# A change to a kernel

A Trainium2 kernel in raw Bass. Each change is traced through the code before it is run; then its result is given, and at the end why.

## The inputs

From the reference program:

~~~python
D_MODEL = 1024
BATCH = 1
SEQ = 1024
DEPTH = 1
DEC_BATCH = 8
DEC_SEQ = 1
PAST_LEN = 8192
PAGE_SIZE = 128
D_POOL = D_MODEL // 2
D_MLSTM = D_MODEL - D_POOL
POOL_WINDOWS = (2, 4, 8, 16)
POOL_GROUPS = len(POOL_WINDOWS)
POOL_GC = D_POOL // POOL_GROUPS
POOL_BUF = max(POOL_WINDOWS) - 1
NH = 4
DH = D_MLSTM // NH
MLSTM_CHUNK = 64
D_FF = 4 * D_MODEL
IN_DIM = D_POOL + 4 * D_MLSTM + 2 * NH
ALPHA = (2.0 * DEPTH) ** 0.25
BETA = (8.0 * DEPTH) ** -0.25
LN_EPS = 1e-5
kernel_name = "hymba_pool_mlstm_deepnorm_step"
_drawn_inputs = setup_inputs
def setup_inputs(seed: int = 0) -> dict:
    key = jax.random.key(seed)
    ks = jax.random.split(key, 24)
    nrm = jax.random.normal
    f32 = jnp.float32
    x_prompt = nrm(ks[0], (BATCH, SEQ, D_MODEL), f32)
    x_sample = nrm(ks[1], (DEC_BATCH, DEC_SEQ, D_MODEL), f32)
    state_pool = nrm(ks[2], (DEPTH, DEC_BATCH, POOL_BUF, D_POOL), f32)
    state_C = 0.5 * nrm(ks[3], (DEPTH, DEC_BATCH, NH, DH, DH), f32)
    state_n = 0.5 * nrm(ks[4], (DEPTH, DEC_BATCH, NH, DH), f32)
    state_m = nrm(ks[5], (DEPTH, DEC_BATCH, NH), f32)
    w_in = nrm(ks[6], (DEPTH, D_MODEL, IN_DIM), f32) * D_MODEL ** -0.5
    i_bias = 0.1 * nrm(ks[7], (DEPTH, NH), f32)
    f_bias = jnp.broadcast_to(jnp.linspace(3.0, 6.0, NH, dtype=f32), (DEPTH, NH)) + 0.1 * nrm(ks[8], (DEPTH, NH), f32)
    b_gate = jnp.concatenate([i_bias, f_bias], axis=-1)
    w_pool = nrm(ks[9], (DEPTH, POOL_GROUPS, POOL_GC, POOL_GC), f32) * POOL_GC ** -0.5
    pool_scale = 1.0 + 0.02 * nrm(ks[10], (DEPTH, D_POOL), f32)
    w_out = nrm(ks[11], (DEPTH, D_MODEL, D_MODEL), f32) * (D_MODEL ** -0.5) * BETA
    ln1_g = 1.0 + 0.02 * nrm(ks[12], (DEPTH, D_MODEL), f32)
    ln1_b = 0.02 * nrm(ks[13], (DEPTH, D_MODEL), f32)
    w_ff1 = nrm(ks[14], (DEPTH, D_MODEL, D_FF), f32) * D_MODEL ** -0.5
    b_ff1 = 0.02 * nrm(ks[15], (DEPTH, D_FF), f32)
    w_ff2 = nrm(ks[16], (DEPTH, D_FF, D_MODEL), f32) * (D_FF ** -0.5) * BETA
    b_ff2 = 0.02 * nrm(ks[17], (DEPTH, D_MODEL), f32)
    ln2_g = 1.0 + 0.02 * nrm(ks[18], (DEPTH, D_MODEL), f32)
    ln2_b = 0.02 * nrm(ks[19], (DEPTH, D_MODEL), f32)
    return {"x_prompt": x_prompt, "x_sample": x_sample,
            "state_pool": state_pool, "state_C": state_C, "state_n": state_n, "state_m": state_m,
            "w_in": w_in, "b_gate": b_gate, "w_pool": w_pool, "pool_scale": pool_scale,
            "w_out": w_out, "ln1_g": ln1_g, "ln1_b": ln1_b, "w_ff1": w_ff1, "b_ff1": b_ff1,
            "w_ff2": w_ff2, "b_ff2": b_ff2, "ln2_g": ln2_g, "ln2_b": ln2_b}
def setup_inputs(seed=0):
    import zlib
    import numpy as np
    out = dict(_drawn_inputs(seed))
    spreads = {}
    factors = {'pool_scale': 21.752,
     'ln1_g': 2.777,
     'b_ff1': 4.704,
     'b_ff2': 18.593,
     'ln2_g': 8.333,
     'ln2_b': 8.223,
     'ln1_b': 6.832}
    for name, (base, spread) in spreads.items():
        noise = np.random.default_rng([zlib.crc32(name.encode()), seed]).standard_normal(out[name].shape)
        drawn = base * np.exp(spread * noise) if base else spread * noise
        out[name] = jnp.asarray(drawn.astype(out[name].dtype))
    for name, factor in factors.items():
        out[name] = (out[name] * factor).astype(out[name].dtype)
    return out
~~~

## The kernel

This version passes the check below. Parts that the changes do not touch are left out, as marked.

~~~python
from contextlib import ExitStack
import concourse.bass as bass
from concourse import mybir
F32, F32R = mybir.dt.float32, mybir.dt.float32r
ACT = mybir.ActivationFunctionType
ALU = mybir.AluOpType
AX = mybir.AxisListType
P = 128
SEQ, NS = 1024, 8
D = 1024
KC = D // P
NT = SEQ + NS
NBLK = 3
BLK = NT // NBLK
NH, DH = 4, 128
# ... lines 16 to 31 left out
PROJ = [("A", 0), ("B", 0), ("A", 1), ("B", 1), ("A", 2), ("B", 2), ("A", 3), ("B", 3), ("U", 1), ("U", 0)]
U_OUT = 1 + len(PROJ)
# ... lines 34 to 39 left out
def build_layer(nc, a):
    ctx = ExitStack()
    with ctx:
        base = (nc.sbuf_base + 63) // 64 * 64
        R = {}
        def at(name, shape, off, dt=F32):
            size = 4
            for s in shape[1:]:
                size *= s
            R[name] = off + size
            return nc.alloc_sbuf_tensor_at(name, shape, dt, offset=base + off)
        XROW = NT * 4
        o_xh, o_xl, o_r1 = 0, KC * XROW, 2 * KC * XROW
        o_r2 = 3 * KC * XROW
        o_raw = 4 * KC * XROW
# ... lines 55 to 59 left out
        Y = at("y_acc", [P, KC, NT], o_r1)
        RAW = at("w_raw", [P, 2, KC * UW], o_raw)
# ... lines 62 to 68 stand in the diff
        o_fa = o_raw + 2 * SLOT
        SR = [at(f"s_raw{q}", [P, KC, UW], o_raw + SLOT * q) for q in range(2)]
# ... lines 71 to 79 left out
        Z = at("z_acc", [P, 4, 4, HALF], o_r2)
# ... lines 81 to 83 left out
        SPN = at("state_pool_nat", [P, 4 * P], o_r2 + 3 * XROW + 16384)
        CN = at("const_nat", [P, P], o_r2 + 3 * XROW + 16384 + 2048)
# ... lines 86 to 91 left out
        def put(name, shape, dt=F32):
            t = at(name, shape, cur[0], dt)
            cur[0] = (R[name] + 31) // 32 * 32
            return t
        ONES = put("ones", [P, P])
        BC = put("bc_cols", [P, 4, NH, NS])
        COLS = put("gate_cols", [P, NCH, 4, NH])
        SM = put("sample_qkv", [P, 3, NH, NS])
        US = put("u_last", [P, 4, NBUF + NS])
        NO = put("n_out", [P, 36])
        WSUM = put("win_state", [P, 4, NS])
        INV = put("inv_count", [P, 16])
        o_lay = cur[0]
        E = put("decay", [P, 2, P])
        PT = put("probs", [P, 2, P])
        KW = put("k_weighted", [P, 2, P])
        QI = put("q_inter", [P, 2, P])
        HN = put("h_nat", [P, 2, P])
        VA = put("v_aug", [P, 2, DH + 1])
        CA = put("state_ring", [P, 3, DH + 1])
        WP = put("w_pool_sb", [P, 4, P])
        RBH = put("rows_hi", [P, NT], F32R)
        RBL = put("rows_lo", [P, NT], F32R)
# ... lines 115 to 120 stand in the diff
        CST = put("const_T", [P, 92])
# ... lines 122 to 129 stand in the diff
        TU = at("t_out", [P, 2, HALF], o_fa + 2 * XROW + 2 * HALF * 4)
        o_xn = o_fa + 2 * XROW + 4 * HALF * 4
        XN = at("x_nat", [P, 2, D], o_xn)
        RS = at("res_nat", [P, 2, D], o_xn + 8192)
        o_top = [o_r2, o_r2 + 2 * TOP, o_xn]
# ... lines 135 to 145 left out
        B_, S_, T_, D_, N_ = bank[3:8]
        def sem(name):
            return ctx.enter_context(nc.semaphore(name))
# ... lines 149 to 157 left out
        pool_step, smp_kept, wsum_ready = sem("pool_step"), sem("smp_kept"), sem("wsum_ready")
# ... lines 159 to 161 left out
        hn_ready, P_ready, kw_ready, qi_ready = sem("hn_ready"), sem("P_ready"), sem("kw_ready"), sem("qi_ready")
# ... lines 163 to 170 stand in the diff
        cat_hi, cat_lo, heads0_hi = sem("cat_hi"), sem("cat_lo"), sem("heads0_hi")
# ... lines 172 to 230 left out
        def quad(i, m=None):
            ms = slice(4 * (i // 2), 4 * (i // 2) + 4) if m is None else 4 * (i // 2) + m
            return Y[:, ms, HALF * (i % 2):HALF * (i % 2 + 1)]
# ... lines 234 to 236 left out
        for t in range(NOP * len(GROUPS)):
            for m in range(4):
                if t // NOP == 0 and t % NOP in Z_OF:
                    copy_no[t, m] = len(copy_no) + 1
                else:
# ... lines 242 to 247 stand in the diff
        w_out_v = a["w_out"][0].rearrange("(k p) n -> p k n", p=P)
        w1_v = a["w_ff1"][0].rearrange("(k p) n -> p k n", p=P)
        w2_v = a["w_ff2"][0].rearrange("(k p) n -> p k n", p=P)
        hs_v = nc.dram_tensor("h_first", (FG // P, P, NT), F32, kind="Internal").ap().rearrange("c p n -> p c n")
        ops_v = nc.dram_tensor("h_ops", (NOP, NSU, P, HALF), F32, kind="Internal").ap().rearrange("x u p n -> x p u n")
# ... lines 253 to 255 left out
        n0T = CST[:, 60:92].rearrange("p (b h) -> p h b", h=NH)
        pr, sa = slice(0, SEQ), slice(SEQ, NT)
# ... lines 258 to 262 left out
        def outputs_to(u):
            return N_GATE + 6 * u if u < U_OUT else N_PROJ + 2 * (u - U_OUT + 1)
# ... lines 265 to 285 left out
            return (gap % 3, gap // 3) if gap >= 0 else (None, None)
# ... lines 287 to 292 stand in the diff
        @block.sync
        def _(sp):
# ... lines 295 to 300 left out
            for u in range(1, U_OUT):
                kind, j = PROJ[u - 1]
# ... lines 303 to 305 left out
                if kind == "U":
# ... lines 307 to 418 left out
        def norm1(pool, t):
# ... lines 420 to 422 left out
            nc.gpsimd.tensor_scalar(RS[0:n, q, :], RS[0:n, q, :], LNT[0:n, t % 3, 16:17], LNT[0:n, t % 3, 17:18],
                                    ALU.mult, ALU.add).then_inc(ln_norm, 1)
        @block.gpsimd
        def _(pool):
            G = nc.gpsimd
            G.memset(IDN[:, :], 0.0).then_inc(pool_step, 1)
# ... lines 429 to 431 left out
            G.memset(ONES[:, :], 1.0).then_inc(consts, 1)
            sel = TA[:, 0:2 * NH * P].rearrange("p (g h m) -> p g h m", g=2, h=NH)
            G.memset(sel, 0.0).then_inc(pool_step, 1)
# ... lines 435 to 438 left out
            G.tensor_copy(SEL[:, :, :, :], sel).then_inc(consts, 1)
            G.memset(VA[:, :, DH:DH + 1], 1.0).then_inc(consts, 1)
# ... lines 441 to 445 left out
            pool.dma_start(SPN[0:NS * NBUF, :], a["state_pool"][0].rearrange("b r c -> (b r) c")).then_inc(small_in, 16)
# ... lines 447 to 452 left out
            G.memset(RC[:, :], 0.0).then_inc(consts, 1)
            G.memset(TN[0:NH, :], 1.0).then_inc(pool_step, 1)
            pool.wait_ge(pool_step, 4)
            G.memset(TN[0:NH, pr].rearrange("h (c t) -> h c t", t=P)[:, :, 0:1], 0.0).then_inc(consts, 1)
            pool.dma_start(a["pool_s"][0, :, 0:NBUF - 1, :], a["state_pool"][0, :, 1:NBUF, :]).then_inc(outs, 16)
# ... lines 458 to 464 stand in the diff
                                pattern=[[0, 2], [1, P]], channel_multiplier=-1).then_inc(Em_ready, 1)
            def final_state(h):
                pool.wait_ge(C_ready, NCH * (h + 1))
                pool.dma_start(a["C_p"][0, 0, h, :, :], CA[:, NCH % 3, 0:DH]).then_inc(state_out, 16)
# ... lines 469 to 473 left out
            for h in range(NH):
# ... lines 475 to 479 left out
                    keep(h + 1, (2,))
# ... lines 481 to 489 stand in the diff
            pool.wait_ge(nat_read, 2)
# ... lines 491 to 499 stand in the diff
                    if x < len(TILES):
                        if x >= 2:
                            pool.wait_ge(res_done, x - 1)
                        token_dma(pool, XN[0:TILES[x][1], x % 2, :], a["x_prompt"], a["x_sample"], x, True, xn_in[x % 2])
                norm1(pool, t)
            pool.wait_ge(res_done, len(TILES))
            pool.wait_ge(dn_done, 4 * NOP * len(GROUPS))
            for i, name in enumerate(("ln2_g", "ln2_b")):
                pool.dma_start(GB[:, i, :], a[name][0:1, :].to_broadcast([P, D])).then_inc(gb_in, 16)
            pool.wait_ge(gb_in, 32)
            for t, (t0, n) in enumerate(TILES[:8]):
                if t < 6:
                    pool.wait_ge(l2_norm, 2 * t + 2)
                    G.tensor_tensor(OUT[t % 3][0:n, :], OUT[t % 3][0:n, :], GB[0:n, 0, :], ALU.mult).then_inc(l2_pool, 1)
                    pool.wait_ge(l2_pool, t + 1)
                else:
# ... lines 516 to 522 stand in the diff
            A = nc.scalar.activation
            def split_hi(u):
# ... lines 525 to 534 left out
            A(SMALL[:, 3:4], ONES[:, 0:1], ACT.Copy)
# ... lines 536 to 549 left out
            A(CST[:, :], B_[:, 0:92], ACT.Copy).then_inc(stT_read, 1)
            act.wait_ge(stT_ready, 2)
            A(SPT[:, :, :, :].rearrange("p g b r -> p g (b r)"),
              S_[:, :].rearrange("p (g n) -> p g n", g=4)[:, :, 0:NS * NBUF], ACT.Copy).then_inc(stT_read, 1)
            def evac(u, i):
                kind, j = PROJ[u - 1]
# ... lines 556 to 559 left out
                if kind == "U":
                    A(Y[:, UCH[u, f], blk(b)], src, ACT.Copy).then_inc(gemm_read, 1)
                elif kind == "A":
                    if j >= 2 and i == 0:
                        act.wait_ge(smp_kept, 3 * (j - 1))
                    A(QKV[j % 2][:, f, blk(b)], src, ACT.Copy, scale=(DH ** -0.5 if f else 1.0)).then_inc(gemm_read, 1)
                elif f == 0:
                    A(QKV[j % 2][:, 2, blk(b)], src, ACT.Copy).then_inc(gemm_read, 1)
                else:
                    A(Y[:, 4 + j, blk(b)], src, ACT.Sigmoid).then_inc(gemm_read, 1)
# ... lines 570 to 589 left out
            def decay_and_v(p):
# ... lines 591 to 600 left out
                A(VA[:, :, 0:DH], T_[:, 256:512].rearrange("p (i n) -> p i n", i=2), ACT.Copy).then_inc(v_ready, 1)
# ... lines 602 to 621 left out
            def cat_hi_part(b, heads):
                ks = slice(4, 8) if heads else slice(0, 4)
                if heads and b == 1:
                    act.wait_ge(y_ready, NPAIR)
                if heads and b == NBLK - 1:
                    act.wait_ge(smp_y, 1)
                if not heads:
                    act.wait_ge(mixed_read, 10 + b)
                A(XH[:, ks, blk(b)], Y[:, ks, blk(b)], ACT.Copy).then_inc(cat_hi, 1)
            for i, g in enumerate((3, 2, 1, 0)):
                for b in range(NBLK):
                    act.wait_ge(mixed, 3 * i + b + 1)
                    A(Y[:, g, blk(b)], bank[b][:, 0:BLK], ACT.Copy, scale=CST[:, PS + g:PS + g + 1]).then_inc(mixed_read, 1)
# ... lines 635 to 641 left out
            def mix_evac(u, f):
# ... lines 643 to 645 left out
                if f == 0 and j == 0:
                    act.wait_ge(cat_lo, 2 * b + 2)
                A(Y[:, 2 * j + f, blk(b)], bank[n % 3][:, 0:BLK], ACT.Copy).then_inc(gemm_read, 1)
# ... lines 649 to 652 left out
            def x1_T(t):
                t0, n = TILES[t]
                act.wait_ge(nT_ready, t + 1)
                for f in range(KC):
                    A(Y[:, f, t0:t0 + n], (T_, D_)[f // 4][:, P * (f % 4):P * (f % 4) + n], ACT.Identity,
                      scale=CST[:, G1 + f:G1 + f + 1], bias=CST[:, B1 + f:B1 + f + 1]).then_inc(xv_ready, 1)
                act.wait_ge(xv_ready, KC * (t + 1))
                A(XH[:, :, t0:t0 + n], Y[:, :, t0:t0 + n], ACT.Copy).then_inc(x1_hi, 1)
            for u in range(U_OUT, U_FFN):
                b, j = (u - U_OUT) // 4, (u - U_OUT) % 4
                mix_evac(u, 0)
                if u == U_OUT:
# ... lines 665 to 671 stand in the diff
                    ln1_sqrt(3 * (b - 1) + j)
                mix_evac(u, 1)
                if u < U_FFN - 1:
                    split_hi(u + 2)
# ... lines 676 to 682 stand in the diff
                n, c, b = N_OUT + i, i % 4, i // 4
# ... lines 684 to 737 left out
            def w_hi_part(t):
# ... lines 739 to 745 left out
                elif t < 3:
# ... lines 747 to 759 left out
            def last_ln1(i):
# ... lines 761 to 766 stand in the diff
                last_ln1(i)
# ... lines 768 to 770 left out
                elif i == 8:
                    act.wait_ge(t_sum, 3)
                    A(TH[1][:, :, :], TS[1][:, :, :], ACT.Copy).then_inc(t_hi, 1)
                elif i == 9:
                    act.wait_ge(t_sum, 4)
                    A(TH[2][:, :, :], TS[2][:, :, :], ACT.Copy).then_inc(t_hi, 1)
                elif i == 10:
                    s_hi_12(at_unit(0, 0), 0)
                elif i == 11:
# ... lines 780 to 834 left out
        def _(dve):
            V = nc.vector
            stt = V.scalar_tensor_tensor
# ... lines 838 to 873 left out
            for g, w in enumerate(WINDOWS):
                V.tensor_reduce(WSUM[:, g, :], SPT[:, g, :, NBUF - (w - 1):NBUF], AX.X, ALU.add).then_inc(wsum_ready, 1)
# ... lines 876 to 907 left out
            for i, (g, src) in enumerate(((1, last_of_chunk), (1, of_samples), (2, of_samples), (3, of_samples))):
                onehot = IDN[:, 32 * g:32 * g + NH].rearrange("p (h o) -> p h o", o=1).to_broadcast([P, NH, NS])
                ins = V.tensor_tensor(ST[:, i, :, :], src.to_broadcast([P, NH, NS]), onehot, ALU.mult)
            row(ins, ROW_RX)
            def gate_columns():
# ... lines 913 to 918 left out
                V.tensor_copy(BC[:, :, :, :].rearrange("p k h b -> p (k h b)"), N_[:, 0:P]).then_inc(colT_read, 1)
            def gate_h(p):
                h, j, cs = pair(p)
                dve.wait_ge(s_ready, p + 2)
                V.tensor_tensor(Y[:, 4 + h, cs], S_[:, 256:512], Y[:, 4 + h, cs], ALU.mult).then_inc(y_ready, 1)
            def att1(p):
# ... lines 925 to 928 left out
                V.tensor_tensor(QI[:, :, :].rearrange("p i n -> p (i n)"), QKV[h % 2][:, 0, cs], B_[:, 256:512],
                                ALU.mult).then_inc(qi_ready, 1)
                dve.wait_ge(v_ready, p + 1)
                V.tensor_tensor(KW[:, :, :], T_[:, 0:256].rearrange("p (i n) -> p i n", i=2),
                                COLS[:, 2 * j:2 * j + 2, 2, h:h + 1].to_broadcast([P, 2, P]), ALU.mult).then_inc(kw_ready, 1)
                dve.wait_ge(s_ready, p + 1)
                dve.wait_ge(Em_ready, p + 1)
                V.tensor_tensor(PT[:, :, :].rearrange("p i n -> p (i n)"), S_[:, 0:256],
                                E[:, :, :].rearrange("p i n -> p (i n)"), ALU.mult).then_inc(P_ready, 1)
                if p:
                    gate_h(p - 1)
            def att2(p):
                h, j, _ = pair(p)
                dve.wait_ge(dC_ready, p + 1)
                for i in range(2):
# ... lines 944 to 947 left out
                    else:
# ... lines 949 to 951 left out
                        stt(new, old, BC[:, 0, h, c:c + 1], d, ALU.mult, ALU.add).then_inc(C_ready, 1)
            def att3(p):
                h, j, _ = pair(p)
                dve.wait_ge(num_ready, p + 1)
                den = N_[:, 0:258].rearrange("p (i n) -> p i n", i=2)[:, :, DH]
                V.tensor_tensor(SMALL[:, 32:34], den, COLS[:, 2 * j:2 * j + 2, 3, h], ALU.max).then_inc(den_ready, 1)
                dve.wait_ge(den_ready, 2 * p + 1)
                stt(SMALL[:, 34:36], den, -1.0, SMALL[:, 32:34], ALU.mult, ALU.max).then_inc(den_ready, 1)
# ... lines 960 to 967 stand in the diff
                if j == PAIRS - 1:
                    dve.wait_ge(C_ready, NCH * (h + 1))
                    V.tensor_copy(NO[:, 32 + h:33 + h], CA[:, NCH % 3, DH:DH + 1]).then_inc(ncol_ready, 1)
# ... lines 971 to 975 left out
            def window(g, n_out):
                w = WINDOWS[g]
                u = Y[:, g, :]
# ... lines 979 to 981 left out
                V.tensor_tensor(ST[:, 9, 0, :], WSUM[:, g, :], u[:, sa], ALU.add)
                win(V.tensor_tensor(TA[:, 9:8 + SEQ], u[:, 1:SEQ], u[:, 0:SEQ - 1], ALU.add))
                src, dst, d = TA, TB, 2
                while d < w:
                    win(V.tensor_tensor(dst[:, 8:8 + SEQ], src[:, 8:8 + SEQ], src[:, 8 - d:8 - d + SEQ], ALU.add))
                    src, dst, d = dst, src, 2 * d
                win(V.tensor_tensor(TAIL[:, 0:w - 1], src[:, 8:8 + w - 1], INV[:, 0:w - 1], ALU.mult))
                win(V.tensor_tensor(TAIL[:, 0:w - 1], TAIL[:, 0:w - 1], u[:, 0:w - 1], ALU.subtract))
                V.tensor_copy(u[:, 0:w - 1], TAIL[:, 0:w - 1])
                stt(u[:, w - 1:SEQ], src[:, 8 + w - 1:8 + SEQ], 1.0 / w, u[:, w - 1:SEQ], ALU.mult, ALU.subtract)
                stt(u[:, sa], ST[:, 9, 0, :], 1.0 / w, u[:, sa], ALU.mult, ALU.subtract).then_inc(pooled, 1)
            smp_c = [0]
            def step(ins):
# ... lines 995 to 1001 stand in the diff
                    split_lo(u + 1)
# ... lines 1003 to 1005 left out
                    dve.wait_ge(wsum_ready, 4)
# ... lines 1007 to 1014 stand in the diff
                    part, p = gap_pair(u, i)
# ... lines 1016 to 1019 left out
            gate_h(NPAIR - 1)
            def cat_lo_part(b, heads):
                ks = slice(4, 8) if heads else slice(0, 4)
                if heads and b == 0:
                    dve.wait_ge(y_ready, NPAIR)
# ... lines 1025 to 1064 stand in the diff
                V.bn_stats(L[:, 6:12], x1).then_inc(stats, 1)
                dve.wait_ge(stats, 3 * t + 1)
                V.bn_aggr(L[:, 12:14], L[:, 0:12]).then_inc(stats, 1)
                dve.wait_ge(stats, 3 * t + 2)
                V.tensor_scalar(L[:, 14:15], L[:, 13:14], EPS, None, ALU.add).then_inc(stats, 1)
            def scale_and_shift(t, sqrt_done, numbers):
# ... lines 1071 to 1074 left out
                stt(L[:, 17:18], L[:, 12:13], -1.0, L[:, 16:17], ALU.mult, ALU.mult).then_inc(numbers, 1)
            def ln1_a(t):
# ... lines 1077 to 1081 left out
                for half in range(2):
                    cs = slice(512 * half, 512 * (half + 1))
                    last = stt(RS[0:n, q, cs], XN[0:n, q, cs], ALPHA, (B_, S_)[half][0:n, :], ALU.mult, ALU.add)
# ... lines 1085 to 1088 left out
            def ln1_b(t):
                t0, n = TILES[t]
                dve.wait_ge(x1_hi, t + 1)
                V.tensor_tensor(XL[:, :, t0:t0 + n], Y[:, :, t0:t0 + n], XH[:, :, t0:t0 + n].bitcast(F32),
                                ALU.subtract).then_inc(x1_lo, 1)
            def ffn_lo(i):
                s = U_FFN + i
                q = (s + 1) % 2
                dve.wait_ge(hi_done, s + 1)
# ... lines 1098 to 1114 stand in the diff
                    if j >= 2 or b == 2 and j == 0:
                        ln1_b(t - 2 if j else t - 1)
                    if u < U_FFN - 1:
                        split_lo(u + 2)
# ... lines 1119 to 1125 stand in the diff
                S2, S1, S4 = (SS[r][:, x, :].rearrange("p (k n) -> p k n", n=P) for x in range(3))
                V.tensor_tensor(S1, w21, w22, ALU.add).then_inc(s_sum, 1)
# ... lines 1128 to 1151 left out
            def up_unit(j, r, last=False):
# ... lines 1153 to 1158 left out
                V.tensor_tensor(halves(HT[:, 0, 0:HALF]), halves(TMP[:, 0, :]), pair_sum(PC), ALU.add).then_inc(up_added, 1)
# ... lines 1160 to 1170 left out
                V.tensor_tensor(halves(HT[:, 1, HALF:NT]), halves(TMP[:, 0, :]), pair_sum(PA[r]), ALU.add).then_inc(up_added, 1)
# ... lines 1172 to 1178 left out
                V.tensor_tensor(halves(HT[:, 0, HALF:NT]), halves(TMP[:, 1, :]), pair_sum(PD), ALU.add).then_inc(up_added, 1)
# ... lines 1180 to 1196 left out
            def d_sums(g, x):
# ... lines 1198 to 1203 left out
                if x == 1:
# ... lines 1205 to 1208 left out
                    V.tensor_tensor(s1, a21, a22, ALU.add).then_inc(d_sum, 1)
# ... lines 1210 to 1238 left out
            def d_add(t, m):
# ... lines 1240 to 1255 left out
                if g == 0:
                    stt(y, y, ALPHA, pair_sum(PM[m]), ALU.mult, ALU.add).then_inc(dn_added, 1)
                else:
                    V.tensor_tensor(y, y, pair_sum(PM[m]), ALU.add).then_inc(dn_added, 1)
            def combine_first():
                dve.wait_ge(dn_added, add_no[NOP * 3 + 2, 3])
                y11 = quad(0)
                V.tensor_tensor(y11, y11, Z[:, 0, :, :], ALU.add).then_inc(combined, 1)
            def combine_t1():
                dve.wait_ge(dn_added, add_no[NOP * 3 + 3, 3])
                y12, y22 = quad(1), quad(3)
                V.tensor_tensor(y12, y12, Z[:, 1, :, :], ALU.add).then_inc(combined, 1)
                stt(y22, y22, ALPHA, Z[:, 1, :, :], ALU.mult, ALU.add).then_inc(combined, 1)
            def combine_t2():
                dve.wait_ge(dn_added, add_no[NOP * 3 + 4, 3])
                y12 = quad(1)
                V.tensor_tensor(Z[:, 2, :, :], Z[:, 2, :, :], Z[:, 0, :, :], ALU.add).then_inc(combined, 1)
                dve.wait_ge(combined, 4)
                V.tensor_tensor(y12, y12, Z[:, 2, :, :], ALU.add).then_inc(combined, 1)
            def combine_t3(x, m):
                if x == 0:
                    dve.wait_ge(dn_added, add_no[NOP * 3 + 5, 3])
                    V.tensor_tensor(Z[:, 3, :, :], Z[:, 3, :, :], Z[:, 2, :, :], ALU.add).then_inc(combined, 1)
                else:
# ... lines 1280 to 1282 left out
                    V.tensor_tensor(y, y, Z[:, 3, :, :], ALU.add).then_inc(combined, 1)
# ... lines 1284 to 1293 left out
            def add_down(m):
# ... lines 1295 to 1302 left out
                stt(y, z, CST[:, B2 + o:B2 + o + 1], y, ALU.add, ALU.add).then_inc(down_read, 1)
# ... lines 1304 to 1312 left out
            def ln2_gain(t):
                n = TILES[t][1]
                dve.wait_ge(l2_norm, 2 * t + 2)
                V.tensor_tensor(OUT[t % 3][0:n, :], OUT[t % 3][0:n, :], GB[0:n, 0, :], ALU.mult).then_inc(l2_g, 1)
# ... lines 1317 to 1408 left out
            V.tensor_tensor(OUT[2][0:n, :], OUT[2][0:n, :], GB[0:n, 1, :], ALU.add).then_inc(l2_last, 1)
        @block.tensor
        def _(pe):
            def mm(out, lhsT, rhs, start=True, stop=True):
                return nc.tensor.matmul(out, lhsT, rhs, start=start, stop=stop, skip_group_check=True)
            def tr(out, in_):
                n = in_.shape[0]
                return nc.tensor.transpose(out, in_, IDN[0:n, 0:n])
# ... lines 1417 to 1450 left out
            tr(B_[:, 0:92], CN[0:92, :]).then_inc(stT_ready, 1)
# ... lines 1452 to 1487 left out
            def att2(p):
# ... lines 1489 to 1491 left out
                for i in range(2):
                    last = mm(D_[:, 129 * i:129 * (i + 1)], KW[:, i, :], VA[:, i, :])
                last.then_inc(dC_ready, 1)
            def att3(p):
# ... lines 1496 to 1501 left out
                for i in range(2):
                    c = 2 * j + i
                    out = N_[:, 129 * i:129 * (i + 1)]
                    last = mm(out, PT[:, i, :], VA[:, i, :], True, c == 0)
                    if c:
                        last = mm(out, QI[:, i, :], CA[:, c % 3, :], False, True)
# ... lines 1508 to 1518 stand in the diff
                if u == 3:
                    pe.wait_ge(colT_read, 3)
                    pe.wait_ge(consts, 4)
                for i in range(6):
# ... lines 1523 to 1525 left out
                    if u == 2 and i == 1:
                        pe.wait_ge(dve_row, ROW_RX)
                        pe.wait_ge(stT_read, 2)
                        for x in range(2):
                            for c in range(4):
                                last = tr((T_, D_)[x][:, P * c:P * (c + 1)], RC[:, P * (4 * x + c):P * (4 * x + c + 1)])
                            last.then_inc(colT, 1)
                        mm(N_[:, 0:P], ONES[:, :], ST[:, 0:4, :, :].rearrange("p a h b -> p (a h b)")).then_inc(colT, 1)
# ... lines 1534 to 1536 left out
            for i, g in enumerate((3, 2, 1, 0)):
                pe.wait_ge(pooled, i + 1)
                for b in range(NBLK):
                    if i == 0:
                        pe.wait_ge(gemm_read, N_PROJ - 2 + b)
                    else:
                        pe.wait_ge(mixed_read, 3 * (i - 1) + b + 1)
# ... lines 1544 to 1562 stand in the diff
            def norm_T(t):
# ... lines 1564 to 1567 left out
                for f in range(KC):
                    last = tr((T_, D_)[f // 4][:, P * (f % 4):P * (f % 4) + n], RS[0:n, t % 2, P * f:P * (f + 1)])
                last.then_inc(nT_ready, 1)
            for u in range(U_OUT, U_FFN):
                b, j = (u - U_OUT) // 4, (u - U_OUT) % 4
# ... lines 1573 to 1579 stand in the diff
                        pe.wait_ge(mixed_read, 10 + n - N_PROJ)
                    unit_product(u, f, b, n, (4, 5, 6, 7, 0, 1, 2, 3),
                                 operands if j == f == 0 else None).then_inc(gemm_done, 1)
                    if b == 0:
                        if u == U_OUT and f == 0:
                            for g in range(4):
                                last = tr(B_[0:NBUF + NS, P * g:P * (g + 1)], US[:, g, :])
# ... lines 1587 to 1602 stand in the diff
                            norm_T(t - 1)
            mix_T(6)
# ... lines 1605 to 1614 left out
            def product(out, w_hi, w_lo, x_hi_, x_lo_, start, stop):
                for i in range(2):
                    o, ns = out[:, i, 0:HB], slice(HB * i, HB * (i + 1))
                    for k in range(4):
                        mm(o, w_hi(k), x_hi_[:, k, ns], start and k == 0, False)
# ... lines 1620 to 1742 left out
~~~

## The check

Each version is built for the chip and then run in the instruction-level simulator with its race detector on. The run must end, and the outputs must be finite and agree with the reference within bounds. A version can fail by a data race, a semaphore race, a deadlock, NaN or inf, wrong values, a read of memory that it has not written, or a refusal by the build. The simulator fills memory that was never written with NaN and refuses most reads of bytes that still belong to an earlier tile.

## Change 1, to the kernel above

~~~diff
--- before.py
+++ after.py
@@ -62,7 +62,8 @@
         WH = at("w_hi", [P, 2, KC * UW], o_wh, F32R)
         WL = at("w_lo", [P, 2, KC * UW], o_wl, F32R)
         QKV = [at("qkv0", [P, 3, NT], o_r2 + 3 * XROW), at("qkv1", [P, 3, NT], o_r2)]
-        C0 = at("sample_C", [P, NH, NS, DH], o_r2 + 3 * XROW)
+        C0 = at("sample_C", [P, 32, DH], o_r2 + 3 * XROW)
+        PROD = at("state_prod", [P, 16, DH], o_r2)
         TB = at("win_b", [P, 8 + NT], o_r2 + 3 * XROW + 16384)
         TOP = 4 * HALF * 4
         SLOT = 22528
@@ -115,6 +116,8 @@
         SEL = put("select", [P, 2, NH, P], F32R)
         TA = put("win_a", [P, 8 + NT])
         ST = put("sample_tmp", [P, 10, NH, NS])
+        ROWSEL = put("row_of_state", [P, NS, NH])
+        IW = put("state_decay", [P, 8])
         o_end = cur[0] - 256
         LNT = at("ln_stats", [P, 3, 20], o_end)
         IDN = put("identity", [P, P])
@@ -122,8 +125,10 @@
         SMALL = put("small", [P, 64])
         TAIL = SMALL[:, 49:64]
         assert base + cur[0] <= nc.sbuf_usable_end, (base + cur[0], nc.sbuf_usable_end)
-        VM = at("v_masked", [P, 2, 4, P], o_lay)
-        KVN = at("kv_sample_nat", [P, 2, P], o_lay + 4096)
+        SN = at("sample_rows_nat", [P, 3, P], o_lay)
+        QKS = at("state_qk", [P, 2, 32], o_lay + 1536)
+        VS = at("state_v", [P, P], o_lay + 2048)
+        RP = at("state_qC", [P, 2, P], o_lay + 2560)
         HC = at("h_blk", [P, 2, 4, BLK], o_fa + 4096)
         HT = at("h_unit", [P, 2, NT], o_fa)
         TMP = at("up_tmp", [P, 2, HALF], o_fa + 2 * XROW)
@@ -163,8 +168,9 @@
         C_ready, den_ready, r_ready, y_ready = sem("C_ready"), sem("den_ready"), sem("r_ready"), sem("y_ready")
         ncol_ready, state_out = sem("ncol_ready"), sem("state_out")
         c_in, prod_ready, smp_num = sem("c_in"), sem("prod_ready"), sem("smp_num")
+        sn_out, qk_in, vs_in, qC_ready = sem("sn_out"), sem("qk_in"), sem("vs_in"), sem("qC_ready")
         smp, smp_y, smp_n = sem("smp_step"), sem("smp_y"), sem("smp_n")
-        kvs_T, kvs_read, vm_ready, outer_ready = sem("kvs_T"), sem("kvs_read"), sem("vm_ready"), sem("outer_ready")
+        kvs_T, kvs_read = sem("kvs_T"), sem("kvs_read")
         C_new, c_out = sem("C_new"), sem("c_out")
         win_step, pooled, mixed, mixed_read = sem("win_step"), sem("pooled"), sem("mixed"), sem("mixed_read")
         nat_T, nat_read, nat_out, outs = sem("nat_T"), sem("nat_read"), sem("nat_out"), sem("outs")
@@ -242,6 +248,10 @@
                     add_no[t, m] = len(add_no) + 1
         def at_unit(j, r):
             return lambda k, c: j * (2 * k) + (k * r + c)
+        sn_d = nc.dram_tensor("sample_rows_d", (3, NS * NH, DH), F32, kind="Internal").ap()
+        state_v = lambda x, q: x[0].rearrange("b h d e -> (b h) d e")[:, 32 * q:32 * (q + 1), :]
+        def in_rows(plane):
+            return plane.rearrange("p x y -> p (x y)").rearrange("p (b h) -> p h b", h=NH)
         def blk(b):
             return slice(BLK * b, BLK * (b + 1))
         w_in_v = a["w_in"][0].rearrange("(k p) n -> p k n", p=P)
@@ -287,6 +297,7 @@
         UCH = {(9, 0): 3, (9, 1): 2, (10, 0): 1, (10, 1): 0}
         ROW_PAD, ROW_INV, ROW_M, ROW_NEGM, ROW_Z, ROW_A, ROW_W, ROW_LO, ROW_RX = 1, 2, 6, 7, 8, 9, 10, 11, 12
         NPAIR = NH * PAIRS
+        CAT_ORDER = ((1, True), (1, False), (2, False), (2, True))
         LN1_LAST = {1: ((0, 7),), 2: ((1, 6),), 3: ((0, 8),), 4: ((1, 7),), 6: ((1, 8),)}
         L2_BANK = (6, 0, 6, 0, 6, 0, 6, 0, 3)
         LN2_EARLY = {9: 0, 11: 1, 13: 2, 17: 3, 19: 4, 21: 5}
@@ -458,7 +469,8 @@
             def keep(h, js):
                 for j in js:
                     pool.wait_ge(gemm_read, N_GATE + 12 * h + 3 * j + 3)
-                    G.tensor_copy(SM[:, j, h, :], QKV[h % 2][:, j, sa]).then_inc(smp_kept, 1)
+                    G.tensor_copy(in_rows(SM[:, j, :, :])[:, h, :] if j == 1 else SM[:, j, h, :],
+                                  QKV[h % 2][:, j, sa]).then_inc(smp_kept, 1)
             def mask(p):
                 pool.wait_ge(E_ready, 2 * (p + 1))
                 G.affine_select(out=E[:, :, :], in_=E[:, :, :], compare_op=ALU.is_ge, fill=0.0, base=0,
@@ -481,9 +493,16 @@
                 final_state(h)
                 if h == NH - 2:
                     pool.wait_ge(num_ready, PAIRS * (NH - 1))
-                    for s in range(NH):
-                        pool.dma_start(C0[:, s, :, :], a["state_C"][0, :, s, :, :].rearrange("b d e -> d b e"))\
-                            .then_inc(c_in, 16)
+                    for q in range(4):
+                        pool.dma_start(C0[32 * q:32 * (q + 1), :, :], state_v(a["state_C"], q)).then_inc(c_in, 16)
+            pool.wait_ge(kvs_read, 1)
+            pool.dma_start(sn_d.rearrange("c r d -> r c d"), SN[0:32, :, :]).then_inc(sn_out, 16)
+            pool.wait_ge(sn_out, 16)
+            for q in range(4):
+                pool.dma_start(QKS[32 * q:32 * (q + 1), :, :],
+                               sn_d[0:2, :, 32 * q:32 * (q + 1)].rearrange("c r x -> r c x")).then_inc(qk_in, 16)
+            for q in range(4):
+                pool.dma_start(VS[32 * q:32 * (q + 1), :], sn_d[2]).then_inc(vs_in, 16)
             pool.wait_ge(nat_read, 1)
             pool.dma_start(a["pool_p"][0, 0, :, :], UN[0:NBUF, :]).then_inc(nat_out, 16)
             pool.dma_start(a["pool_s"][0, :, NBUF - 1, :], UN[NBUF:NBUF + NS, :]).then_inc(nat_out, 16)
@@ -491,9 +510,11 @@
             for h in range(NH):
                 pool.dma_start(a["n_s"][0, :, h, :], NN[NS * h:NS * (h + 1), :]).then_inc(nat_out, 16)
             pool.dma_start(a["n_p"][0, 0, :, :], NN[32:36, :]).then_inc(nat_out, 16)
-            for h in range(NH):
-                pool.wait_ge(C_new, NS * (h + 1))
-                pool.dma_start(a["C_s"][0, :, h, :, :].rearrange("b d e -> d b e"), C0[:, h, :, :]).then_inc(c_out, 16)
+            for x in range(2):
+                pool.wait_ge(C_new, x + 1)
+                for q in range(4):
+                    pool.dma_start(state_v(a["C_s"], q)[:, 16 * x:16 * (x + 1), :],
+                                   C0[32 * q:32 * (q + 1), 16 * x:16 * (x + 1), :]).then_inc(c_out, 16)
             pool.wait_ge(nat_out, 16 * 7)
             for t in range(len(TILES)):
                 for x in ((0, 1) if t == 0 else (t + 1,)):
@@ -516,7 +537,7 @@
                     pool.wait_ge(l2_g, t - 5)
                 G.tensor_tensor(OUT[t % 3][0:n, :], OUT[t % 3][0:n, :], GB[0:n, 1, :], ALU.add).then_inc(l2_b, 1)
             pool.wait_ge(outs, 16 * 3)
-            pool.wait_ge(c_out, 16 * NH)
+            pool.wait_ge(c_out, 128)
             pool.wait_ge(state_out, 16 * NH)
         @block.scalar
         def _(act):
@@ -665,7 +686,7 @@
                     act.wait_ge(nat_T, 1)
                     A(UN[0:NBUF + NS, :], B_[0:NBUF + NS, :], ACT.Copy).then_inc(nat_read, 1)
                     act.wait_ge(kvs_T, 1)
-                    A(KVN[0:32, :, :], T_[0:32, 0:256].rearrange("p (i n) -> p i n", i=2), ACT.Copy).then_inc(kvs_read, 1)
+                    A(SN[0:32, :, :], T_[0:32, 0:384].rearrange("p (i n) -> p i n", i=3), ACT.Copy).then_inc(kvs_read, 1)
                     act.wait_ge(nat_T, 2)
                     A(NN[0:36, :], D_[0:36, 0:P], ACT.Copy).then_inc(nat_read, 1)
                 if b and j < 3:
@@ -676,7 +697,7 @@
                 else:
                     ffn_hi(1)
                 if b == 0:
-                    cat_hi_part(1 + j // 2, j % 2 == 0)
+                    cat_hi_part(*CAT_ORDER[j])
                 elif j >= 1:
                     x1_T(3 * (b - 1) + j - 1)
             def hidden(i):
@@ -761,6 +782,7 @@
                 for kind, t in LN1_LAST.get(i, ()):
                     (ln1_sqrt, x1_T)[kind](t)
             act.wait_ge(state_out, 16 * NH)
+            act.wait_ge(C_new, 2)
             ln1_sqrt(6)
             for i in range(12):
                 hidden(i)
@@ -960,8 +982,6 @@
                 dve.wait_ge(den_ready, 2 * p + 2)
                 if p:
                     dve.wait_ge(hn_ready, 2 * p)
-                if p >= NPAIR - NH:
-                    V.tensor_copy(ST[:, 7, p - (NPAIR - NH), :], N_[:, 264:264 + NS])
                 if p == NPAIR - NH:
                     V.tensor_copy(ST[:, 5:7, :, :].rearrange("p a h b -> p (a h b)"), N_[:, 300:364])
                 V.reciprocal(SMALL[:, 36:38], SMALL[:, 34:36]).then_inc(r_ready, 1)
@@ -995,7 +1015,7 @@
                 smp_c[0] += 1
                 ins.then_inc(smp, 1)
                 dve.wait_ge(smp, smp_c[0])
-            q_s, k_s, v_s = SM[:, 0, :, :], SM[:, 1, :, :], SM[:, 2, :, :]
+            q_s, k_s, v_s = SM[:, 0, :, :], in_rows(SM[:, 1, :, :]), SM[:, 2, :, :]
             iw_s, dw_s, em_s = BC[:, 1, :, :], BC[:, 2, :, :], BC[:, 3, :, :]
             for u in range(1, U_OUT):
                 if u > 1:
@@ -1007,8 +1027,14 @@
                 if u == 9:
                     dve.wait_ge(smp_kept, 3 * NH)
                     V.tensor_tensor(ST[:, 0, :, :], q_s, k_s, ALU.mult)
-                    step(V.tensor_tensor(ST[:, 2, :, :], q_s, iw_s, ALU.mult))
-                    V.tensor_tensor(ST[:, 1, :, :], n0T, ST[:, 2, :, :], ALU.mult).then_inc(prod_ready, 1)
+                    step(V.tensor_tensor(in_rows(ST[:, 2, :, :]), q_s, iw_s, ALU.mult))
+                    V.tensor_tensor(ST[:, 1, :, :], n0T, in_rows(ST[:, 2, :, :]), ALU.mult).then_inc(prod_ready, 1)
+                    V.tensor_tensor(in_rows(ST[:, 8, :, :]), v_s, dw_s, ALU.mult).then_inc(smp_n, 1)
+                    step(V.tensor_reduce(ROWSEL[:, :, :].rearrange("p b h -> p (b h)"),
+                                         IDN[:, :].rearrange("p (q r) -> p r q", q=4), AX.X, ALU.add))
+                    step(V.tensor_tensor(ST[:, 9, :, :].rearrange("p h b -> p (h b)").rearrange("p (b h) -> p b h", h=NH),
+                                         ROWSEL[:, :, :], iw_s.rearrange("p h b -> p b h"), ALU.mult))
+                    step(V.tensor_reduce(IW[:, 0:1], ST[:, 9:10, :, :].rearrange("p o h b -> p o (h b)"), AX.X, ALU.add))
                     V.memset(TA[:, 0:8], 0.0)
                     win(V.memset(TB[:, 0:8], 0.0))
                 for i in range(6):
@@ -1025,40 +1051,50 @@
                     V.tensor_copy(XH[:, ks, blk(b)], Y[:, ks, blk(b)]).then_inc(heads0_hi, 1)
                     dve.wait_ge(heads0_hi, 1)
                 else:
-                    dve.wait_ge(cat_hi, 2 * b + (0 if heads else 1))
+                    dve.wait_ge(cat_hi, 1 if b == 0 else 2 + CAT_ORDER.index((b, heads)))
                 V.tensor_tensor(XL[:, ks, blk(b)], Y[:, ks, blk(b)], XH[:, ks, blk(b)].bitcast(F32),
                                 ALU.subtract).then_inc(cat_lo, 1)
             s_, nq, num = ST[:, 5, :, :], ST[:, 6, :, :], ST[:, 7, :, :]
             step(V.tensor_tensor(s_, s_, dw_s, ALU.mult))
             V.tensor_tensor(ST[:, 3, :, :], s_, v_s, ALU.mult)
             step(V.tensor_tensor(nq, nq, s_, ALU.add))
-            V.tensor_tensor(num, num, ST[:, 3, :, :], ALU.add)
             step(V.tensor_tensor(ST[:, 4, :, :], nq, em_s, ALU.max))
             cat_lo_part(0, True)
             step(stt(nq, nq, -1.0, ST[:, 4, :, :], ALU.mult, ALU.max))
             step(V.reciprocal(ST[:, 4, :, :], nq))
-            step(V.tensor_tensor(num, num, ST[:, 4, :, :], ALU.mult))
-            V.tensor_tensor(Y[:, 4:8, sa], Y[:, 4:8, sa], num, ALU.mult).then_inc(smp_y, 1)
             V.tensor_tensor(ST[:, 0, :, :], k_s, dw_s, ALU.mult)
-            V.tensor_tensor(ST[:, 8, :, :], v_s, dw_s, ALU.mult).then_inc(smp_n, 1)
             NO_s = NO[:, 0:32].rearrange("p (h b) -> p h b", h=NH)
             step(V.tensor_tensor(NO_s, n0T, iw_s, ALU.mult))
             V.tensor_tensor(NO_s, NO_s, ST[:, 0, :, :], ALU.add).then_inc(smp_n, 1)
+            def state_planes(x):
+                return C0[:, 16 * x:16 * (x + 1), :]
+            def of_planes(c, x):
+                return QKS[:, c, 16 * x:16 * (x + 1)].rearrange("p (x o) -> p x o", o=1).to_broadcast([P, 16, DH])
+            def q_times_C(x):
+                dve.wait_ge(c_in, 64)
+                dve.wait_ge(qk_in, 64)
+                if x:
+                    dve.wait_ge(qC_ready, x)
+                step(V.tensor_tensor(PROD[:, :, :], state_planes(x), of_planes(0, x), ALU.mult))
+                for n in (8, 4, 2):
+                    step(V.tensor_tensor(PROD[:, 0:n, :], PROD[:, 0:n, :], PROD[:, n:2 * n, :], ALU.add))
+                V.tensor_tensor(RP[:, x, :], PROD[:, 0, :], PROD[:, 1, :], ALU.add).then_inc(qC_ready, 1)
+            def sample_heads():
+                dve.wait_ge(smp_num, 1)
+                step(V.tensor_tensor(num, N_[:, 0:32].rearrange("p (b h) -> p h b", h=NH), ST[:, 3, :, :], ALU.add))
+                step(V.tensor_tensor(num, num, ST[:, 4, :, :], ALU.mult))
+                V.tensor_tensor(Y[:, 4:8, sa], Y[:, 4:8, sa], num, ALU.mult).then_inc(smp_y, 1)
+            def new_C(x):
+                dve.wait_ge(vs_in, 64)
+                if x == 0:
+                    dve.wait_ge(qC_ready, 2)
+                else:
+                    dve.wait_ge(C_new, x)
+                step(V.tensor_tensor(PROD[:, :, :], VS[:, :].rearrange("p (o e) -> p o e", o=1).to_broadcast([P, 16, DH]),
+                                     of_planes(1, x), ALU.mult))
+                stt(state_planes(x), state_planes(x), IW[:, 0:1], PROD[:, :, :], ALU.mult, ALU.add).then_inc(C_new, 1)
             cat_lo_part(0, False)
             split_lo(U_OUT + 1)
-            def vmask(i):
-                dve.wait_ge(kvs_read, 1)
-                if i >= 2:
-                    dve.wait_ge(outer_ready, i - 1)
-                V.tensor_tensor(VM[0:32, i % 2, :, :], KVN[0:32, 1:2, :].to_broadcast([32, 4, P]),
-                                IDN[0:32, 4 * i:4 * i + 4].rearrange("p (a o) -> p a o", o=1).to_broadcast([32, 4, P]),
-                                ALU.mult).then_inc(vm_ready, 1)
-            def new_C(i):
-                dve.wait_ge(outer_ready, i + 1)
-                for x in range(4):
-                    h, s = (4 * i + x) // NS, (4 * i + x) % NS
-                    stt(C0[:, h, s, :], C0[:, h, s, :], BC[:, 1, h, s:s + 1], (B_, N_)[i % 2][:, P * x:P * (x + 1)],
-                        ALU.mult, ALU.add).then_inc(C_new, 1)
             def variance(x0, x1, t, stats):
                 L = LNT[0:TILES[t][1], t % 3, :]
                 V.bn_stats(L[:, 0:6], x0)
@@ -1098,17 +1134,20 @@
                 V.tensor_tensor(WL[:, q, :], RAW[:, q, :], WH[:, q, :].bitcast(F32), ALU.subtract).then_inc(lo_done, 1)
             for u in range(U_OUT, U_FFN):
                 b, j = (u - U_OUT) // 4, (u - U_OUT) % 4
-                if u == U_OUT:
-                    vmask(0)
                 if b == 0:
-                    vmask(2 * j + 1)
-                    new_C(2 * j)
                     split_lo(u + 2)
                     if j < 3:
-                        vmask(2 * j + 2)
-                    new_C(2 * j + 1)
-                    cat_lo_part(1 + j // 2, j % 2 == 0)
-                else:
+                        cat_lo_part(*CAT_ORDER[j])
+                    if j in (1, 2):
+                        q_times_C(j - 1)
+                    elif j == 3:
+                        new_C(0)
+                        sample_heads()
+                else:
+                    if b == 1 and j == 0:
+                        cat_lo_part(*CAT_ORDER[3])
+                    elif b == 1 and j == 3:
+                        new_C(1)
                     t = 3 * (b - 1) + j
                     if j < 3:
                         ln1_a(t)
@@ -1119,7 +1158,7 @@
                     else:
                         ffn_lo(1)
             dve.sem_inc(down_read, 3)
-            dve.wait_ge(c_out, 16 * NH)
+            dve.wait_ge(c_out, 128)
             def s_sums(n, r):
                 dve.wait_ge(s_in[r], n(8, 16) if r == 0 else n(8, 8))
                 w11, w12, w21, w22 = (SR[r][:, 4 * (x % 2):4 * (x % 2) + 4, P * (x // 2):P * (x // 2 + 1)] for x in range(4))
@@ -1508,11 +1547,8 @@
                 if p >= NPAIR - NH:
                     s = p - (NPAIR - NH)
                     if s == 0:
-                        pe.wait_ge(c_in, 16 * NH)
                         pe.wait_ge(prod_ready, 1)
-                        mm(N_[:, 300:364], ONES[:, :], ST[:, 0:2, :, :].rearrange("p a h b -> p (a h b)"))
-                    for b in range(NS):
-                        last = mm(N_[:, 264 + b:265 + b], C0[:, s, b, :], ST[:, 2, s, b:b + 1])
+                        last = mm(N_[:, 300:364], ONES[:, :], ST[:, 0:2, :, :].rearrange("p a h b -> p (a h b)"))
                 last.then_inc(num_ready, 1)
             for u in range(1, U_OUT):
                 pe.wait_ge(lo_done, u + 1)
@@ -1544,19 +1580,14 @@
                     mm(bank[b][:, 0:BLK], WP[:, g, :], Y[:, g, blk(b)]).then_inc(mixed, 1)
                 if i == 0:
                     att1(NPAIR)
-            def outer(i):
-                pe.wait_ge(vm_ready, i + 1)
-                if i >= 2:
-                    pe.wait_ge(C_new, 4 * (i - 1))
-                mm((B_, N_)[i % 2][:, :], KVN[0:32, 0, :],
-                   VM[0:32, i % 2, :, :].rearrange("p a n -> p (a n)")).then_inc(outer_ready, 1)
             def mix_T(t):
                 t0, n = TILES[t]
                 pe.wait_ge(gemm_read, N_PROJ + KC * (t // 3 + 1))
                 if t:
                     pe.wait_ge(res_done, t)
                 else:
-                    pe.wait_ge(C_new, 32)
+                    pe.wait_ge(nat_read, 2)
+                    pe.wait_ge(kvs_read, 1)
                 for f in range(KC):
                     last = tr((B_, S_)[f // 4][0:n, P * (f % 4):P * (f % 4 + 1)], Y[:, f, t0:t0 + n])
                 last.then_inc(mixT_ready, 1)
@@ -1573,7 +1604,7 @@
                 pe.wait_ge(lo_done, u + 1)
                 def operands(k, b=b):
                     if k in (0, 4):
-                        pe.wait_ge(cat_lo, 2 * b + (1 if k else 2))
+                        pe.wait_ge(cat_lo, 2 * b + (1 if k and b < 2 else 2))
                 for f in range(2):
                     n = N_PROJ + 2 * (u - U_OUT) + f
                     if n < N_PROJ + 3:
@@ -1587,16 +1618,17 @@
                             last.then_inc(nat_T, 1)
                             pe.wait_ge(smp_n, 2)
                             pe.wait_ge(ncol_ready, NH)
-                            tr(T_[0:32, 0:P], SM[:, 1, :, :].rearrange("p h b -> p (h b)"))
-                            tr(T_[0:32, P:2 * P], ST[:, 8, :, :].rearrange("p h b -> p (h b)")).then_inc(kvs_T, 1)
+                            for x, rows in enumerate((ST[:, 2, :, :], SM[:, 1, :, :], ST[:, 8, :, :])):
+                                last = tr(T_[0:32, P * x:P * (x + 1)], rows.rearrange("p x y -> p (x y)"))
+                            last.then_inc(kvs_T, 1)
                             tr(D_[0:36, 0:P], NO[:, :]).then_inc(nat_T, 1)
-                        else:
-                            pe.wait_ge(nat_read, 1)
-                            outer(2 * j + f - 1)
+                        elif j == 3 and f == 0:
+                            pe.wait_ge(qC_ready, 2)
+                            for x in range(2):
+                                last = mm(N_[:, 0:32], RP[:, x, :], ROWSEL[:, :, :].rearrange("p b h -> p (b h)"), x == 0, x == 1)
+                            last.then_inc(smp_num, 1)
                     else:
                         t = 3 * (b - 1) + j
-                        if b == 1 and j == f == 0:
-                            outer(7)
                         if f == 0 and j < 3:
                             mix_T(t)
                         elif f == 1 and j >= 1:
~~~

### Trace

1. The diff, hunk by hunk.
 - C0 becomes [P, 32, DH] with the same 16384 bytes. PROD (8192 bytes) is placed at o_r2, over QKV[1].
 - ROWSEL (128 bytes) and IW (32 bytes) are put after ST, just before `o_end = cur[0] - 256`.
 - VM and KVN give way to SN, QKS, VS and RP, from o_lay to o_lay+3584.
 - Semaphores sn_out, qk_in, vs_in and qC_ready come; vm_ready and outer_ready go.
 - sn_d, state_v, in_rows and CAT_ORDER are defined.
 - Pool: `keep` stores k in row order, C0 loads in 4 DMAs, a DRAM round trip of the rows is added, and C_s is stored in two halves on C_new 1 and 2.
 - ACT: SN copy from T_[0:32, 0:384], new cat order, `act.wait_ge(C_new, 2)`.
 - DVE: the num copy is removed; u == 9 computes ST[:,8], ROWSEL and IW; q_times_C, sample_heads and new_C are added and placed in the output units; c_out target is 128.
 - PE: the 8 small matmuls per head and `outer` are removed; three transposes and a ROWSEL matmul into N_[:, 0:32] are added; mix_T(0) has new waits.

2. Row layout. `in_rows` maps (h, b) to flat 4b+h. SM plane 1 and ST planes 2 and 8 are written through it, so the transposes give SN row 4b+h. state_v orders rows "(b h)", and QKS[32q+r, c, x] holds element 32q+x of row r, which matches C0[32q+r, x, :]. ROWSEL[p, r] sums IDN over 4 groups, so it is 1 where p % 32 = r. The final `N_[:, 0:32]` is read as "(b h) -> h b". The arithmetic agrees.

3. Do SN, QKS, VS or RP overwrite live E, PT, KW or QI? ACT writes SN after kvs_T, which PE raises after att3 of the last pair in its own order; Pool's DMAs follow kvs_read. RP is written by DVE after qk_in. The old tiles are dead by then. PROD over QKV[1]: PE's attention products precede kvs_T, the DVE reads raise `qi_ready`, which PE waits for in att1 and att3 before kvs_T, and keep's reads are covered by smp_kept 12. This closes.

4. cat counts. ACT's cat_hi is 1 for block 0, then CAT_ORDER index i brings it to 2+i, and DVE waits `2 + CAT_ORDER.index(...)`. cat_lo is 2 after block 0, then 3 (1,True), 4 (1,False), 5 (2,False), 6 (2,True). PE waits 3 and 4 for b = 1 and 6 for b = 2. ACT's mix_evac waits 4 and 6. Agreed.

5. Does the sample chain in unit U_OUT+3 cycle? PE after f = 0 waits qC_ready 2, raised by DVE at j = 2. q_times_C(1) needs c_in 64 and qk_in 64, from Pool DMAs issued after kvs_read. DVE at j = 3 first runs split_lo, then new_C(0), then waits smp_num. PE raises smp_num after qC_ready 2. ACT reaches `smp_y` in cat_hi_part(2, True) only after its mix_evac and split_hi of that unit. No cycle appears up to here.

6. mix_T(0) loses C_new 32. B_ was last read by ACT for UN (nat_read 1), T_ for SN (kvs_read 1), D_ for NN (nat_read 2). S_ was read by gate_h, before smp_n 2 on DVE. Those waits close it.

7. Pool's C_s stores. The loop is `for x in range(2): pool.wait_ge(C_new, x + 1)`. At x = 0 the value 1 comes from new_C(0) at b = 0, j = 3. At x = 1 Pool waits for C_new 2. Only after that do `pool.wait_ge(nat_out, 16 * 7)` and the loop issuing `token_dma(pool, XN[...], ..., xn_in[x % 2])` follow on the same queue. So no XN tile is loaded before C_new 2.

8. Who raises C_new to 2? `new_C(x)` increments once. new_C(1) stands under `elif b == 1 and j == 3`. Before it, DVE runs b = 1 with j = 0, 1 and 2, and each has `if j < 3: ln1_a(t)` with t = 0, 1, 2.

9. Does ln1_a(0) need XN? It contains `stt(RS[0:n, q, cs], XN[0:n, q, cs], ALPHA, ...)`. XN is filled by the Pool DMA that increments xn_in. The wait on xn_in lies in omitted lines, but the read is printed, and a correct DVE must wait for that load before the stt.
 The cycle is then: DVE at b = 1, j = 0 waits for xn_in of tile 0; Pool waits for C_new 2 before issuing that DMA; C_new stays 1 until DVE reaches j = 3. In the old code C_new reached 32 during b = 0: the four iterations call new_C(0) to new_C(7) at 4 each. Pool therefore passed before ln1_a(0). The move of new_C(1) into b = 1 breaks that.

10. Could another queue fill XN, or ln1_a(0) be skipped? The printed token_dma names `pool` as its queue, and t = 0 begins with x in (0, 1), so the first two tiles are both behind the wait. DVE's loop order is fixed. Nothing closes the suspicion.

11. Remaining place: LNT at o_end. ROWSEL and IW now sit inside the last 256 bytes: bytes 0 to 95 are the tail of ST plane 9, 96 to 223 ROWSEL, 224 to 255 IW. LNT covers 0 to 239; slot 2 spans 160 to 239, and its column 16 is byte 224, which is IW[:, 0]. Tile 2's statistics thus go over ROWSEL, and its scale (written by scale_and_shift, whose body is partly omitted) over IW[:, 0], which new_C(1) reads at j = 3. Whether that write comes before the read is in omitted lines. The run stops earlier, at ln1_a(0), so this is a secondary fault at most.

12. Operand legality: PSUM is read only by DVE and ACT, the DVE inputs start at partition 0, and GpSimd touches SBUF alone. The SBUF growth is 160 bytes.

13. Weighing. The layout, cat counts and PSUM waits hold. The DVE–Pool cycle is certain on every schedule: ln1_a(0) needs a DMA that Pool issues only after C_new 2, and DVE raises that later. The IW overlay would show up after it. The forecast is a hang in the first block of the normalisation.

Verdict before the run: it deadlocks (chance of passing: 4 in 100).

### Result

The version deadlocked.

~~~text
DeadlockException: Deadlock detected!
simulate(): machine quiescent with 42 timeline(s) still parked — deadlock:
  core 0 I-1282: parked on SemWait { wait: SyncWait { sync_type: semaphore, id: 177, ant_name: Some("ln_stats"), wait_mode: sem_ge_imm, wait_value: Some(3), wait_reg: None }, receive_overhead_ns: 8 }
  core 0 I-215: parked on SemWait { wait: SyncWait { sync_type: semaphore, id: 103, ant_name: Some("lo_done"), wait_mode: sem_ge_imm, wait_value: Some(18), wait_reg: None }, receive_overhead_ns: 0 }
  core 0 I-2679: parked on SemWait { wait: SyncWait { sync_type: semaphore, id: 173, ant_name: Some("xn_in0"), wait_mode: sem_ge_imm, wait_value: Some(16), wait_reg: None }, receive_overhead_ns: 11 }
  core 0 I-6409: parked on SemWait { wait: SyncWait { sync_type: semaphore, id: 176, ant_name: Some("res_done"), wait_mode: sem_ge_imm, wait_value: Some(1), wait_reg: None }, receive_overhead_ns: 29 }
[cut]
~~~

## Trying a fix

Steps 7 to 10 found it. `xn_in0` 16 is DVE's wait in `ln1_a(0)`. PE's `mix_T(1)` then lacks `res_done` 1. Likely ACT lacks `ln_stats` 3 and SP `lo_done` 18. The repair must supply `C_new` 2 before `ln1_a(0)`, also clearing step 11's overlay.

~~~diff
--- before.py
+++ after.py
@@ -1144,9 +1144,8 @@
                         new_C(0)
                         sample_heads()
+                        new_C(1)
                 else:
                     if b == 1 and j == 0:
                         cat_lo_part(*CAT_ORDER[3])
-                    elif b == 1 and j == 3:
-                        new_C(1)
                     t = 3 * (b - 1) + j
                     if j < 3:
~~~

`new_C(1)` now needs only `vs_in` 64 and `C_new` 1, both already reached by `new_C(0)`, so Pool can pass to the XN loads. Its read of `IW[:, 0]` precedes every LNT write, and the ROWSEL matmul is covered by `smp_num`. Counts and space stay the same. The remaining risk is a race or a wrong value in the new sample path that the deadlock hid, especially where its tiles overlay others. Chance of passing: 82 in 100.

The patched version passed the check.

The run confirms that `C_new` 2 before `ln1_a(0)` frees the queues, with finite and agreeing outputs; the patched version was not run on a chip. The patch cures the fault. It gives up only the placing of `new_C(1)` among the b = 1 units; the call stood behind `smp_num` on DVE's queue before the patch too. The word "must" in the try is too strong: the cycle could also be broken on Pool's queue, by issuing the XN loads of tiles 0 to 2 and `norm1(0)`, which DVE needs to get through `ln1_a(2)`, ahead of the wait for `C_new` 2. Tying `ln_stats` and `lo_done` to ACT and SP rests on left-out lines. No run tested the overlay of step 11 alone.

## Why change 1 failed

Rule, from the code: a queue runs in order, so a wait blocks every later DMA on it, and the increment that it needs may not depend on one of those DMAs. In the kernel before the change all 32 increments of `C_new` fell in b = 0, ahead of `ln1_a(0)`, which protected the same order of stores and loads. A chip would hang too: the Trainium skill's page on debugging hangs lists an unsatisfiable set of semaphore waits as a usual cause.

The trace in hindsight. The forecast of the trace was right. Steps 7 to 9 decided it. Step 9 inferred the `xn_in` wait from left-out lines, and the message confirms it.

One clause is false: step 5 puts the `c_in` DMAs after `kvs_read`, but Pool issues the C0 loads earlier, at `if h == NH - 2`, before `pool.wait_ge(kvs_read, 1)`; only the `qk_in` DMAs come after it. The step's finding of no cycle does not depend on this.

Step 11's overlay recounts correctly: LNT slot 2 spans bytes 160 to 239, and its column 16 is byte 224, IW[:, 0]. Whether it would have harmed `new_C(1)` at b = 1, j = 3 depends on left-out lines and was not run, since the deadlock came first. The patched version keeps the overlay in memory, but DVE calls `new_C(1)` before `ln1_a(0)`, so its read of IW[:, 0] comes ahead of the statistics of tile 2.

To carry over. When a change moves a producer's last increment into a later loop, check which loads sit behind the matching wait on the consumer's queue, and whether the producer needs one of them first.
